# A change to a kernel

A Trainium2 kernel in Tile for eight cores. Each change is traced through the code before it is run; then its result is given, and at the end why.

## The inputs

From the reference program:

~~~python
D_MODEL = 1024
BATCH = 1
SEQ = 256
DEPTH = 2
DEC_BATCH = 1
DEC_SEQ = 512
PAST_LEN = 128
HEAD_DIM = 64
GRID_W = 64
NA_HEADS = 8
NA_WIN_ROWS = 8
NA_WIN_COLS = 16
NA_QCOLS = 16
NA_KCOLS = 32
GQA_Q_HEADS = 8
GQA_KV_HEADS = 2
AXIAL_THETA = 10000.0
DIFF_HEADS = 8
D_FF = 4 * D_MODEL
ROPE_THETA = 10000.0
Q_BLOCK = 128
NORM_EPS = 1e-6
QK_NORM_EPS = 1e-6
SUBLN_EPS = 1e-5
A_WIDTH = NA_HEADS * HEAD_DIM
B_Q_WIDTH = GQA_Q_HEADS * HEAD_DIM
B_KV_WIDTH = GQA_KV_HEADS * HEAD_DIM
EVEN_IN = 3 * A_WIDTH + B_Q_WIDTH + 2 * B_KV_WIDTH
EVEN_OUT = A_WIDTH + B_Q_WIDTH
EVEN_SPLITS = [A_WIDTH, 2 * A_WIDTH, 3 * A_WIDTH, 3 * A_WIDTH + B_Q_WIDTH,
               3 * A_WIDTH + B_Q_WIDTH + B_KV_WIDTH]
DIFF_WIDTH = 2 * DIFF_HEADS * HEAD_DIM
ODD_IN = 3 * DIFF_WIDTH
ODD_SPLITS = [DIFF_WIDTH, 2 * DIFF_WIDTH]
N_EVEN = (DEPTH + 1) // 2
N_ODD = DEPTH // 2
kernel_name = "hybrid_natten_gqa_diffattn_encoder"
_drawn_inputs = setup_float32
def setup_float32(seed: int = 0) -> dict:
    key = jax.random.key(0)
    ks = jax.random.split(key, 24)
    f32 = jnp.float32
    def normal(k, shape, scale):
        return jax.random.normal(k, shape, dtype=f32) * scale
    def gain(k, shape):
        return 1.0 + 0.02 * jax.random.normal(k, shape, dtype=f32)
    return {
        "x_prompt": normal(ks[0], (BATCH, SEQ, D_MODEL), 1.0),
        "x_sample": normal(ks[1], (DEC_BATCH, DEC_SEQ, D_MODEL), 1.0),
        "ln_mix_e": gain(ks[2], (N_EVEN, D_MODEL)),
        "w_in_e": normal(ks[3], (N_EVEN, D_MODEL, EVEN_IN), D_MODEL ** -0.5),
        "rpb": normal(ks[4], (N_EVEN, NA_HEADS, 2 * NA_WIN_ROWS - 1, 2 * NA_WIN_COLS - 1), 0.02),
        "q_norm_b": gain(ks[5], (N_EVEN, HEAD_DIM)),
        "k_norm_b": gain(ks[6], (N_EVEN, HEAD_DIM)),
        "w_out_e": normal(ks[7], (N_EVEN, EVEN_OUT, D_MODEL), EVEN_OUT ** -0.5),
        "ln_mix_o": gain(ks[8], (N_ODD, D_MODEL)),
        "w_in_o": normal(ks[9], (N_ODD, D_MODEL, ODD_IN), D_MODEL ** -0.5),
        "lambda_q1": normal(ks[10], (N_ODD, HEAD_DIM), 0.1),
        "lambda_k1": normal(ks[11], (N_ODD, HEAD_DIM), 0.1),
        "lambda_q2": normal(ks[12], (N_ODD, HEAD_DIM), 0.1),
        "lambda_k2": normal(ks[13], (N_ODD, HEAD_DIM), 0.1),
        "subln_g": gain(ks[14], (N_ODD, 2 * HEAD_DIM)),
        "w_out_o": normal(ks[15], (N_ODD, DIFF_WIDTH, D_MODEL), DIFF_WIDTH ** -0.5),
        "ln_mlp": gain(ks[16], (DEPTH, D_MODEL)),
        "w_up": normal(ks[17], (DEPTH, D_MODEL, D_FF), D_MODEL ** -0.5),
        "w_down": normal(ks[18], (DEPTH, D_FF, D_MODEL), D_FF ** -0.5),
        "ln_f": gain(ks[19], (D_MODEL,)),
    }
def setup_float32(seed=0):
    import zlib
    import numpy as np
    out = dict(_drawn_inputs(seed))
    spreads = {}
    factors = {'ln_mix_e': 8.0,
     'rpb': 8.0,
     'q_norm_b': 8.0,
     'k_norm_b': 8.0,
     'ln_mix_o': 5.414,
     'lambda_q1': 200.0,
     'subln_g': 134.715,
     'ln_f': 22.993,
     'lambda_q2': 64.0,
     'lambda_k2': 30.24,
     'ln_mlp': 3.363}
    for name, (base, spread) in spreads.items():
        noise = np.random.default_rng([zlib.crc32(name.encode()), seed]).standard_normal(out[name].shape)
        drawn = base * np.exp(spread * noise) if base else spread * noise
        out[name] = jnp.asarray(drawn.astype(out[name].dtype))
    for name, factor in factors.items():
        out[name] = (out[name] * factor).astype(out[name].dtype)
    return out
def setup_inputs():
    return {k: jnp.asarray(v).astype(jnp.bfloat16) for k, v in setup_float32(0).items()}
~~~

## The kernel

This version passes the check below. Parts that the changes do not touch are left out, as marked.

~~~python
import math
from contextlib import ExitStack
import ml_dtypes
import numpy as np
import concourse.bass as bass
from concourse import mybir
from concourse.masks import make_identity
AX = ("core_a", "core_b", "hbm")
F32, F16, BF16 = mybir.dt.float32, mybir.dt.float16, mybir.dt.bfloat16
ALU = mybir.AluOpType
ACTF = mybir.ActivationFunctionType
XAX = mybir.AxisListType.X
GROUPS = [list(range(8))]
NEG = -1.0e30
LAM_INIT = 0.8 - 0.6 * math.exp(-0.3)
U_SCALE = 0.125
# ... lines 17 to 27 left out
def _rope_tables():
# ... lines 29 to 33 left out
    s0 = np.concatenate([-np.sin(ar), np.sin(ar), -np.sin(ac), np.sin(ac)], -1)
# ... lines 35 to 37 left out
    s1 = np.concatenate([-np.sin(a1), np.sin(a1)], -1)
# ... lines 39 to 63 left out
        self.name, self.t0, self.nt, self.groups = name, t0, nt, groups
        self.T = nt * 128
# ... lines 66 to 69 left out
        self.name, self.lt = name, lt
        self.cols = slice(128 * lt, 128 * lt + 256)
def kernel(tc, ins, outs):
    nc = tc.nc
    G0, G1, G2 = Group("s0", 0), Group("s1", 2), Group("p", 0)
# ... lines 75 to 78 left out
    N = 32
    with ExitStack() as es:
        cst = es.enter_context(tc.sbuf_pool(name="cst", bufs=1))
        wk = es.enter_context(tc.sbuf_pool(name="wk", bufs=1))
        rot = es.enter_context(tc.sbuf_pool(name="rot", bufs=3))
        nrm = es.enter_context(tc.sbuf_pool(name="nrm", bufs=1))
        dram = es.enter_context(tc.tile_pool(name="dram", bufs=1, space=bass.MemoryType.DRAM))
        psum = es.enter_context(tc.psum_pool(name="psum", bufs=1))
        def bank(shape, dt, tag):
            return psum.tile(shape, dt, name=tag, tag=tag, bufs={"mm": 3, "ml": 2, "tr": 2, "ov": 1}[tag])
        big = es.enter_context(tc.sbuf_pool(name="big", bufs=1))
        def tile(shape, dt, name, tag=None):
            return big.tile(shape, dt, name=name, tag=tag or name)
        nc.scalar.preload_act_table_set("natural_log_exp_and_others")
        pid = nc.sync.partition_id()
        pid_g = nc.gpsimd.partition_id()
        id_b = cst.tile([128, 128], BF16, name="id_b")
        make_identity(nc, id_b[:])
        id_h = cst.tile([128, 128], F16, name="id_h")
        nc.gpsimd.tensor_copy(id_h[:], id_b[:])
# ... lines 99 to 105 stand in the diff
        xs = ins["x_sample"][0].rearrange("(r j c) d -> j r c d", r=8, j=4)
        xp = ins["x_prompt"][0].rearrange("(r j c) d -> j r c d", r=4, j=2)
        def load_x(g):
            g.xt = tile([128, 2, 1024], BF16, f"x_{g.name}")
            for t in range(2):
                nc.sync.dma_start(out=g.xt[:, t], in_=(xs if g.st is SS else xp)[g.lt + t])
        grow = cst.tile([40, 128], BF16, name="grow")
        nc.scalar.dma_start(out=grow[0:8, :], in_=ins["ln_mix_e"][0].rearrange("(a p) -> a p", p=128))
        tab_sb = cst.tile([15, 128], BF16, name="tab_sb")
# ... lines 115 to 117 left out
        win = tile([128, 8, 6, 64], BF16, "win")
# ... lines 119 to 125 left out
        tab0 = tile([128, 2, 6, 64], F32, "tab0")
        nc.sync.dma_start(out=tab0[:], in_=nc.inline_tensor(l0, name="rope0")[:])
        load_x(G1)
        msk = tile([128, 5 * 384 + 128], BF16, "msk")
        nc.sync.dma_start(out=msk[:], in_=nc.inline_tensor(_masks(), name="namask")[:])
        gqk = cst.tile([128, 2, 64], BF16, name="gqk")
# ... lines 132 to 144 left out
        wo, wup, wdn = {}, {}, {}
        wo[0] = cst.tile([128, 8, 1024], BF16, name="wo0", tag="wo")
        for half in range(2):
# ... lines 148 to 154 left out
        wdn[0] = w0[:, 1].rearrange("p (a n) -> p a n", a=4)
        wup[1] = cst.tile([128, 8, 512], BF16, name="wup1")
        wdn[1] = cst.tile([128, 4, 1024], BF16, name="wdn1")
# ... lines 158 to 168 left out
        sub_b = cst.tile([128, 1], BF16, name="sub_b")
# ... lines 170 to 174 left out
        wio = cst.tile([128, 8, 512], BF16, name="wio")
        tab1 = cst.tile([128, 2, 6, 64], F16, name="tab1")
# ... lines 177 to 181 left out
        late = [lambda: nc.sync.dma_start(out=tab1[:], in_=nc.inline_tensor(l1, name="rope1")[:])]
        late += [lambda i=i: load_mlp(1, i // 2, i % 2) for i in range(4)]
        def load_wo1():
            wo[1] = cst.tile([128, 8, 1024], BF16, name="wo1", tag="wo")
            for q in range(4):
                nc.sync.dma_start(out=wo[1][:, 2 * q : 2 * q + 2],
                                  in_=ins["w_out_o"][0].rearrange("(a p) n -> p a n", p=128)[:, 2 * q : 2 * q + 2])
        def paced(dep, n=1):
            for _ in range(min(n, len(late))):
                after(late.pop(0)(), dep, "pace the weight loads")
        for st in streams:
            st.V = tile([128, st.nt, 2, 128], F16, f"V_{st.name}")
            nc.vector.memset(st.V[:], 1.0)
# ... lines 195 to 219 stand in the diff
        def prep_w():
            nc.vector.tensor_scalar(win[:, :, 0], win[:, :, 0], 0.125, None, ALU.mult)
            for kt in range(8):
                gk = gcol[:, kt : kt + 1]
                nc.vector.tensor_scalar(whi[:, kt], win[:, kt, 0:4], gk, None, ALU.mult)
                if kt < 5:
                    nc.vector.scalar_tensor_tensor(wlo[:, kt], win[:, kt, 0:4], gk, whi[:, kt], ALU.mult, ALU.subtract)
                else:
                    wf = rot.tile([128, 4, 64], F32, name="wf")
                    nc.scalar.mul(wf[:], win[:, kt, 0:4], gk)
                    nc.gpsimd.tensor_tensor(wlo[:, kt], wf[:], whi[:, kt], ALU.subtract)
# ... lines 231 to 248 stand in the diff
        def alloc0(st):
            st.qkT = tile([128, 2, 3, st.T], F16, f"qkT_{st.name}")
# ... lines 251 to 261 stand in the diff
                for b in range(2):
                    nc.tensor.transpose(ps[:, b, c], v[:, t, b].rearrange("p a d -> p (a d)"), id_h[:])
                nc.tensor.transpose(ps[0:64, 2, c], v[:, t, 1, 1], id_h[:])
                nc.tensor.transpose(ps[64:128, 2, c], v[:, t, 1, 0], id_h[:])
# ... lines 266 to 299 stand in the diff
            for w in range(2):
                nc.vector.tensor_tensor(t2v[:, :, :, :, w], q1v[:, :, :, :, 1 - w],
# ... lines 302 to 339 stand in the diff
                else:
                    lst = [(k, 128 * i, 128 * i + 128, k == a, k == b - 1) for i, (a, b) in enumerate(rngs) for k in range(a, b)]
                for k, a, b, first, last in lst:
                    nc.tensor.matmul(po[:, a:b], st.V[:, k, head], pT[:, k, 128 * g.lt + a : 128 * g.lt + b], start=first, stop=last)
                vs, zs = (slice(64 * h, 64 * h + 64) for h in (head, 1 - head))
                rz = rot.tile([128, 256], F32, name="rz")
# ... lines 346 to 351 stand in the diff
            f = src.shape[2]
            dst = tile([128, 8, f], F16, name, tag)
            with tc.collective(replica_groups=GROUPS, shared_outs=[dst[:]], sems=1, stream=g.name) as cc:
                (r,) = cc.sems
                inc = cc.remote_dma_broadcast_einops(dst[:], src, remote_sem=r, rearrange="R p S f -> S p R f")
                cc.wait_inc(r, inc, acquire=[dst[:]])
            return dst
        def allgather_h(g, h):
            dst = tile([128, 8, 8, N], F16, f"hall_{g.name}", HALL[g.name])
            with tc.collective(replica_groups=GROUPS, shared_outs=[dst[:]], sems=1, stream=g.name) as cc:
                (r,) = cc.sems
                inc = cc.remote_dma_broadcast_einops(dst[:], h[:], remote_sem=r, repeat="R p a f -> S p a R f")
                cc.wait_inc(r, inc, acquire=[dst[:]])
            return dst[:].rearrange("p a r f -> p a (r f)")
        def allgather(g, src, dt, name, tag):
            p, f = src.shape
            dst = cst.tile([p, 8, f], dt, name=name, tag=tag)
            with tc.collective(replica_groups=GROUPS, shared_outs=[dst[:]], sems=1, stream=g.name) as cc:
                (r,) = cc.sems
                inc = cc.remote_dma_broadcast_einops(dst[:], src, remote_sem=r, repeat="R p f -> S p R f")
                cc.wait_inc(r, inc, acquire=[dst[:]])
# ... lines 373 to 436 stand in the diff
            st.aT = tile([128, st.nt, st.T], F16, f"aT_{st.name}", "xT_s0" if st is SS else "pT0_p")
# ... lines 438 to 504 stand in the diff
            yt = tile([N, 1024], BF16, f"yt_{s}", f"qk_{s}")
            nc.vector.tensor_copy(yt[:], ps[0:N])
            parts = {"p": [(0, 1024, "wmlp0")], "s0": [(0, 1024, "wo")], "s1": [(0, 512, "wup1"), (512, 1024, "wio")]}[s]
            for d0, d1, tag in parts:
                yall = allgather(g, yt[:, d0:d1], BF16, f"yall_{s}{d0}", tag)
                for jj in range(2):
                    src = yall[:, 4 * jj : 4 * jj + 4]
                    if g.st is SS:
                        ov = outs[1][0].rearrange("(q rr j c) d -> j rr c q d", q=4, rr=2, j=4)[g.lt + jj]
                        for rr in range(2):
                            (nc.sync if rr else nc.scalar).dma_start(out=ov[rr][:, :, d0:d1], in_=src[16 * rr : 16 * rr + 16])
# ... lines 516 to 533 stand in the diff
            nc.gpsimd.tensor_tensor(
                bia[:, v0:v1], src.unsqueeze(1).to_broadcast([128, v1 - v0, 384]),
# ... lines 536 to 551 stand in the diff
        nc.vector.reduce_sum(lsum[:], lprod[:], axis=XAX)
        lex = cst.tile([128, 2], F32, name="lex")
        nc.scalar.activation(lex[:], lsum[:], ACTF.Exp)
        lam = cst.tile([128, 8], F32, name="lam")
        nc.vector.scalar_tensor_tensor(lam[:, 0:1], lex[:, 0:1], LAM_INIT, lex[:, 1:2], ALU.add, ALU.subtract)
        nc.vector.scalar_tensor_tensor(lam[:, 1:2], lam[:, 0:1], -1.0, lam[:, 0:1], ALU.mult, ALU.max)
# ... lines 558 to 600 stand in the diff
~~~

## The check

Each version is built for the chip and then run in the instruction-level simulator with its race detector on. The run must end, and the outputs must be finite and agree with the reference within bounds. A version can fail by a data race, a semaphore race, a deadlock, NaN or inf, wrong values, a read of memory that it has not written, or a refusal by the build. The simulator fills memory that was never written with NaN and refuses most reads of bytes that still belong to an earlier tile. Tile gives a tile its slot at its first write; tiles of one tag take their slots in the order in which the code first writes them, while other ready work may be reordered; a deadlock over slots is found when the kernel is built.

## Change 1, to the kernel above

~~~diff
--- before.py
+++ after.py
@@ -99,7 +99,7 @@
         ones = cst.tile([128, 128], BF16, name="ones")
         nc.vector.memset(ones[:], 1.0)
         eps6 = cst.tile([128, 1], F32, name="eps6")
-        nc.vector.memset(eps6[:], 1e-6)
+        nc.vector.memset(eps6[:], 1024e-6)
         def after(inst, dep, reason):
             tc.add_manual_dep(inst.ins, dep.ins.name,
                               mybir.DependencyInfo(mybir.DependencyClass.Sync, mybir.DependencyReason.DATA), reason=reason)
@@ -195,25 +195,20 @@
         gps = bank([128, 1024], BF16, "tr")
         nc.tensor.transpose(gps[:, 0:8], grow[0:8, :], id_b[0:8, 0:8])
         gcol = cst.tile([128, 40], F32, name="gcol")
-        nc.vector.tensor_copy(gcol[:, 0:8], gps[:, 0:8])
-        def rsqrt(out, in_, scale, bias):
-            nc.scalar.activation(out, in_, ACTF.Ln, bias=bias, scale=scale)
+        nc.vector.tensor_scalar(gcol[:, 0:8], gps[:, 0:8], 32.0, None, ALU.mult)
+        mhalf = cst.tile([128, 4], F32, name="mhalf")
+        nc.vector.memset(mhalf[:], -0.5)
+        def rsqrt(out, in_, n, eps):
+            nc.gpsimd.tensor_scalar(out, in_, n * eps, None, ALU.add)
+            nc.gpsimd.tensor_tensor(out, out, mhalf[:, 0 : out.shape[1]], ALU.pow)
+        def rsqrt_ps(out, in_, eps):
+            nc.scalar.activation(out, in_, ACTF.Ln, bias=eps)
             nc.scalar.activation(out, out, ACTF.Exp, scale=-0.5)
-        def rsqrt_fine(out, in_, scale, eps, w, name):
-            v = rot.tile([128, w], F32, name=f"rv{name}")
-            a = rot.tile([128, w], F32, name=f"ra{name}")
-            nc.vector.tensor_scalar(v[:], in_, scale, eps, ALU.mult, ALU.add)
-            rsqrt(out, v[:], 1.0, 0.0)
-            nc.vector.tensor_tensor(a[:], out, out, ALU.mult)
-            nc.vector.scalar_tensor_tensor(a[:], a[:], -0.5, v[:], ALU.mult, ALU.mult)
-            nc.vector.scalar_tensor_tensor(out, a[:], 1.5, out, ALU.add, ALU.mult)
-        evac_turn = [0]
-        def evac(out, in_):
-            evac_turn[0] += 1
-            if evac_turn[0] % 2:
+        def evac(out, in_, on_act):
+            if on_act:
+                nc.scalar.copy(out, in_)
+            else:
                 nc.vector.tensor_copy(out, in_)
-            else:
-                nc.scalar.copy(out, in_)
         whi = tile([128, 8, 4, 64], BF16, "whi")
         wlo = tile([128, 8, 4, 64], BF16, "wlo")
         wv = tile([128, 8, 2, 64], F16, "wv")
@@ -231,18 +226,19 @@
             for kt in range(8):
                 nc.scalar.mul(wv[:, kt], win[:, kt, 4:6], gcol[:, kt : kt + 1])
         def front0(g):
-            xT = tile([128, 8, 256], BF16, f"xT_{g.name}")
+            g.xT = tile([128, 8, 256], BF16, f"xT_{g.name}")
             ss = rot.tile([128, 2], F32, name=f"ss_{g.name}")
-            for t in range(2):
+            def step(t):
                 ps = bank([128, 8, 128], BF16, "ml")
                 for kt in range(8):
                     nc.tensor.transpose(ps[:, kt], g.xt[:, t, 128 * kt : 128 * kt + 128], id_b[:])
-                nc.vector.tensor_copy(xT[:, :, 128 * t : 128 * t + 128], ps[:])
+                evac(g.xT[:, :, 128 * t : 128 * t + 128], ps[:], False)
                 junk = nrm.tile([128, 1024], BF16, name="junk")
                 nc.scalar.activation(junk[:], g.xt[:, t], ACTF.Square, accum_out=ss[:, t : t + 1])
-            g.rr = tile([128, 2], F32, f"rr_{g.name}")
-            rsqrt_fine(g.rr[:], ss[:], 1.0 / 1024, 1e-6, 2, "x")
-            g.xT = xT
+                if t == 1:
+                    g.rr = tile([128, 2], F32, f"rr_{g.name}")
+                    rsqrt(g.rr[:], ss[:], 1024, 1e-6)
+            return [lambda t=t: step(t) for t in range(2)]
         def keep_x(g):
             g.x = wk.tile([128, 8, N], F32, name=f"xr_{g.name}", tag=f"x0_{g.name}")
             nc.gpsimd.tensor_copy(g.x[:], g.xT[:, :, bass.ds(pid_g * N, N)])
@@ -251,11 +247,13 @@
             st.oT = wk.tile([128, st.T], F16, name=f"oT_{st.name}")
         def alloc_p(st):
             st.pT = [tile([128, st.nt, st.T], F16, f"pT{h}_{st.name}", f"xT_s{h}" if st is SS else None) for h in range(2)]
-        def split_t(g, qk, hl, a):
-            v = hl[:, :, 2 * a : 2 * a + 2]
-            q_ = qk[:, :, 2 * a : 2 * a + 2]
+        def split_prep(g, a):
+            v = g.hl[:, :, 2 * a : 2 * a + 2]
+            q_ = g.qk[:, :, 2 * a : 2 * a + 2]
             nc.scalar.copy(v[:, :, :, 0], q_)
             nc.vector.tensor_tensor(v[:, :, :, 1], q_, v[:, :, :, 0], ALU.subtract)
+        def split_t(g, a):
+            v = g.hl[:, :, 2 * a : 2 * a + 2]
             ps = bank([128, 4, 256], F16, "tr")
             for t in range(2):
                 c = slice(128 * t, 128 * t + 128)
@@ -266,34 +264,45 @@
             nc.vector.tensor_copy(g.st.qkT[:, a, :, g.cols], ps[:, 0:3])
         def proj0(g):
             st = g.st
-            qk = tile([128, 2, 4, 64], F32, f"qk_{g.name}")
+            g.qk = tile([128, 2, 4, 64], F32, f"qk_{g.name}")
             sqq = tile([128, 2, 2, 2, 64], F32, f"sqq_{g.name}", f"x_{g.name}")
-            sq, q1 = sqq[:, 0], sqq[:, 1]
-            for t in range(2):
-                ps = bank([128, 512], F32, "mm")
-                for kt in range(8):
+            g.sq, g.q1 = sqq[:, 0], sqq[:, 1]
+            g.hl = tile([128, 2, 4, 2, 64], F16, f"hl_{g.name}", "win" if g.name == "s0" else "hl")
+            cur = {}
+            def qk_step(t, k0):
+                if k0 == 0:
+                    cur[t] = bank([128, 512], F32, "mm")
+                ps = cur[t]
+                for kt in range(k0, k0 + 2):
                     lt = g.xT[:, kt, 128 * t : 128 * t + 128]
                     nc.tensor.matmul(ps[:, 0:256], lt, whi[:, kt].rearrange("p a d -> p (a d)"), start=kt == 0, stop=False)
                     nc.tensor.matmul(ps[:, 0:256], lt, wlo[:, kt].rearrange("p a d -> p (a d)"), start=False, stop=kt == 7)
+            def v_step(t):
+                ps = cur[t]
                 for kt in range(8):
-                    m = nc.tensor.matmul(ps[:, 256:384], g.xT[:, kt, 128 * t : 128 * t + 128],
-                                         wv[:, kt].rearrange("p a d -> p (a d)"), start=kt == 0, stop=kt == 7)
-                nc.scalar.mul(qk[:, t].rearrange("p a d -> p (a d)"), ps[:, 0:256], g.rr[:, t : t + 1])
-                nc.scalar.activation(sq[:, t].rearrange("p a d -> p (a d)"), ps[:, 128:256], ACTF.Square, scale=g.rr[:, t : t + 1])
+                    nc.tensor.matmul(ps[:, 256:384], g.xT[:, kt, 128 * t : 128 * t + 128],
+                                     wv[:, kt].rearrange("p a d -> p (a d)"), start=kt == 0, stop=kt == 7)
+                nc.scalar.mul(g.qk[:, t].rearrange("p a d -> p (a d)"), ps[:, 0:256], g.rr[:, t : t + 1])
+                nc.scalar.activation(g.sq[:, t].rearrange("p a d -> p (a d)"), ps[:, 128:256], ACTF.Square, scale=g.rr[:, t : t + 1])
                 nc.vector.tensor_scalar(
                     st.V[:, g.lt + t].rearrange("p a (b d) -> p (a b) d", b=2)[:, 0:4:3],
                     ps[:, 256:384].rearrange("p (a d) -> p a d", a=2), g.rr[:, t : t + 1], None, ALU.mult)
-            hl = tile([128, 2, 4, 2, 64], F16, f"hl_{g.name}", "win" if g.name == "s0" else "hl")
-            split_t(g, qk, hl, 0)
-            gv = qk[:, :, 2:4]
+                if t == 1:
+                    split_prep(g, 0)
+                    rope0(g)
+                    split_prep(g, 1)
+            return [f for t in range(2) for f in [lambda t=t, k=k: qk_step(t, k) for k in range(0, 8, 2)] + [lambda t=t: v_step(t)]]
+        def rope0(g):
+            sq, q1 = g.sq, g.q1
+            gv = g.qk[:, :, 2:4]
             sm = rot.tile([128, 4], F32, name="sm")
             nc.vector.reduce_sum(sm[:], sq.rearrange("p t a d -> p (t a) d"), axis=XAX)
             rn = rot.tile([128, 2, 2], F32, name="rn")
-            rsqrt_fine(rn[:].rearrange("p t a -> p (t a)"), sm[:], 1.0 / 64, 1e-6, 4, "q")
+            rsqrt(rn[:].rearrange("p t a -> p (t a)"), sm[:], 64, 1e-6)
             for t in range(2):
                 for a in range(2):
                     nc.vector.scalar_tensor_tensor(q1[:, t, a], gv[:, t, a], rn[:, t, a : a + 1], gq32[:, a], ALU.mult, ALU.mult)
-            tl = slice(st.t0 + g.lt, st.t0 + g.lt + 2)
+            tl = slice(g.st.t0 + g.lt, g.st.t0 + g.lt + 2)
             q1v = q1.rearrange("p t a (h g e) -> p t a h g e", h=2, g=2)
             t2v = sq.rearrange("p t a (h g e) -> p t a h g e", h=2, g=2)
             rsv = tab0[:, 1, tl].rearrange("p t (h g e) -> p t h g e", h=2, g=2)
@@ -302,38 +311,39 @@
                                         rsv[:, :, :, w].unsqueeze(2).to_broadcast([128, 2, 2, 2, 16]), ALU.mult)
             nc.vector.tensor_tensor(q1, q1, tab0[:, 0, tl].unsqueeze(2).to_broadcast([128, 2, 2, 64]), ALU.mult)
             nc.vector.tensor_tensor(gv, q1, sq, ALU.add)
-            split_t(g, qk, hl, 1)
-            return m
-        def attn0(g):
+        def attn0(g, head):
             st = g.st
             nt = st.nt
-            for head in (0, 1):
-                qT, k1, k2 = (st.qkT[:, head, i] for i in range(3))
-                pT = st.pT[head]
-                rngs = []
-                for j in (g.lt, g.lt + 1):
-                    k0, k9 = (max(0, j - 1), min(4, j + 2)) if head == 0 and nt == 4 else (0, nt)
-                    rngs.append((k0, k9))
-                    n = 128 * (k9 - k0)
-                    qs = qT[:, 128 * j : 128 * j + 128]
-                    ks = slice(128 * k0, 128 * k9)
-                    ps = bank([128, 512], F32, "mm")
-                    nc.tensor.matmul(ps[:, 0:n], qs, k1[:, ks], start=True, stop=False)
-                    nc.tensor.matmul(ps[:, 0:n], qs, k2[:, ks], start=False, stop=head == 1)
-                    if head == 0:
-                        b = (bia_s[:, (0, 1, 1, 2)[j], k0 - j + 1 : k9 - j + 1] if nt == 4
-                             else bia_p[:, j, 1 - j : 3 - j])
-                        for q in range(k9 - k0):
-                            nc.tensor.matmul(ps[:, 128 * q : 128 * q + 128], msk[:, 1920:2048], b[:, q],
-                                             start=False, stop=q == k9 - k0 - 1)
-                    nm = rot.tile([128, 1], F32, name="nm")
-                    nc.vector.reduce_max(nm[:], ps[:, 0:n], axis=XAX, negate=True)
-                    e = rot.tile([128, 512], F16, name="e")
-                    nc.scalar.activation(e[:, 0:n], ps[:, 0:n], ACTF.Exp, bias=nm[:])
-                    pt = bank([128, 4, 128], F16, "tr")
+            qT, k1, k2 = (st.qkT[:, head, i] for i in range(3))
+            pT = st.pT[head]
+            rngs = [(max(0, j - 1), min(4, j + 2)) if head == 0 and nt == 4 else (0, nt) for j in (g.lt, g.lt + 1)]
+            es_ = [None, None]
+            def scores(i):
+                j, (k0, k9) = g.lt + i, rngs[i]
+                n = 128 * (k9 - k0)
+                qs = qT[:, 128 * j : 128 * j + 128]
+                ks = slice(128 * k0, 128 * k9)
+                ps = bank([128, 512], F32, "mm")
+                nc.tensor.matmul(ps[:, 0:n], qs, k1[:, ks], start=True, stop=False)
+                nc.tensor.matmul(ps[:, 0:n], qs, k2[:, ks], start=False, stop=head == 1)
+                if head == 0:
+                    b = (bia_s[:, (0, 1, 1, 2)[j], k0 - j + 1 : k9 - j + 1] if nt == 4
+                         else bia_p[:, j, 1 - j : 3 - j])
                     for q in range(k9 - k0):
-                        nc.tensor.transpose(pt[:, q], e[:, 128 * q : 128 * q + 128], id_h[:])
-                    evac(pT[:, k0:k9, 128 * j : 128 * j + 128], pt[:, 0 : k9 - k0])
+                        nc.tensor.matmul(ps[:, 128 * q : 128 * q + 128], msk[:, 1920:2048], b[:, q],
+                                         start=False, stop=q == k9 - k0 - 1)
+                nm = rot.tile([128, 1], F32, name="nm")
+                nc.vector.reduce_max(nm[:], ps[:, 0:n], axis=XAX, negate=True)
+                e = rot.tile([128, 512], F16, name="e")
+                nc.scalar.activation(e[:, 0:n], ps[:, 0:n], ACTF.Exp, bias=nm[:])
+                es_[i] = e
+            def transp(i):
+                j, (k0, k9) = g.lt + i, rngs[i]
+                pt = bank([128, 4, 128], F16, "tr")
+                for q in range(k9 - k0):
+                    nc.tensor.transpose(pt[:, q], es_[i][:, 128 * q : 128 * q + 128], id_h[:])
+                evac(pT[:, k0:k9, 128 * j : 128 * j + 128], pt[:, 0 : k9 - k0], head == 1)
+            def pv():
                 po = bank([128, 256], F32, "ov")
                 if rngs[0] == rngs[1]:
                     lst = [(k, 0, 256, k == 0, k == nt - 1) for k in range(nt)]
@@ -346,6 +356,7 @@
                 nc.scalar.activation(rz[vs], po[zs], ACTF.Ln)
                 nc.scalar.activation(rz[vs], rz[vs], ACTF.Exp, scale=-1.0)
                 nc.vector.tensor_tensor(st.oT[vs, g.cols], po[vs], rz[vs], ALU.mult)
+            return [lambda: scores(0), lambda: scores(1), lambda: transp(0), lambda: transp(1), pv]
         HALL = {"p": "xT_p", "s0": "whi", "s1": "qkT_s"}
         RX = {"p": "win", "s0": "wlo", "s1": "msk"}
         def alltoall(g, src, name, tag):
@@ -373,64 +384,82 @@
             return dst
         def flat(t):
             return t[:].rearrange("p a f -> p (a f)")
-        def norm_cols(g, gidx, dt):
+        def norm_cols(g, gidx, dt, then):
             s, x = g.name, g.x
             sq = nrm.tile([128, 8, N], BF16, name=f"nsq_{s}")
             nc.scalar.activation(sq[:], x[:], ACTF.Square)
             xg = nrm.tile([128, 8, N], F32, name=f"nxg_{s}")
             nc.vector.tensor_tensor(xg[:], x[:], gcol[:, 8 * gidx : 8 * gidx + 8].unsqueeze(2).to_broadcast([128, 8, N]), ALU.mult)
-            ps = bank([128, 256], F32, "ml")
-            for kt in range(8):
-                nc.tensor.matmul(ps[:, 0:N], ones[:], sq[:, kt], start=kt == 0, stop=kt == 7)
-            r = rot.tile([128, N], F32, name=f"nr_{s}")
-            rsqrt(r[:], ps[:, 0:N], 1.0 / 1024, eps6[:])
-            h = nrm.tile([128, 8, N], dt, name=f"nh_{s}")
-            nc.vector.tensor_tensor(h[:], xg[:], r[:].unsqueeze(1).to_broadcast([128, 8, N]), ALU.mult)
-            return h
+            def step():
+                ps = bank([128, 256], F32, "ml")
+                for kt in range(8):
+                    nc.tensor.matmul(ps[:, 0:N], ones[:], sq[:, kt], start=kt == 0, stop=kt == 7)
+                r = rot.tile([128, N], F32, name=f"nr_{s}")
+                rsqrt_ps(r[:], ps[:, 0:N], eps6[:])
+                h = nrm.tile([128, 8, N], dt, name=f"nh_{s}")
+                nc.vector.tensor_tensor(h[:], xg[:], r[:].unsqueeze(1).to_broadcast([128, 8, N]), ALU.mult)
+                then(h)
+            return step
+        def send_h(g):
+            def then(h):
+                g.hall = allgather_h(g, h)
+            return then
         def send_o(g):
             g.orx = alltoall(g, g.st.oT[:, g.cols].rearrange("p (s f) -> p s f", s=8), f"orx_{g.name}", None)
         def out_proj(g, L):
-            s, orx = g.name, g.orx
-            ps = bank([128, 512], F32, "ml")
-            for dt in range(8):
-                for r in range(8):
-                    nc.tensor.matmul(ps[:, N * dt : N * dt + N], wo[L][:, r, 128 * dt : 128 * dt + 128], orx[:, r],
-                                     start=r == 0, stop=r == 7)
-            x1 = wk.tile([128, 8, N], F32, name=f"xm{L}_{s}", tag=f"x1_{s}")
-            nc.vector.tensor_tensor(flat(x1), flat(g.x), ps[:, 0:256], ALU.add)
-            g.x = x1
-            g.hall = allgather_h(g, norm_cols(g, 2 + L, F16))
+            s = g.name
+            def step():
+                ps = bank([128, 512], F32, "ov")
+                for dt in range(8):
+                    for r in range(8):
+                        nc.tensor.matmul(ps[:, N * dt : N * dt + N], wo[L][:, r, 128 * dt : 128 * dt + 128], g.orx[:, r],
+                                         start=r == 0, stop=r == 7)
+                x1 = wk.tile([128, 8, N], F32, name=f"xm{L}_{s}", tag=f"x1_{s}")
+                nc.vector.tensor_tensor(flat(x1), flat(g.x), ps[:, 0:256], ALU.add)
+                g.x = x1
+                g.norm = norm_cols(g, 2 + L, F16, send_h(g))
+            return [step, lambda: g.norm()]
         def mlp(g, L):
             s = g.name
-            u = tile([128, 4, 256], F16, f"u_{s}", f"qk_{s}")
-            for ft in range(4):
-                ps = bank([128, 512], F32, "ml")
-                for kt in range(8):
+            cur = {}
+            def up(ft, half):
+                if half == 0:
+                    cur[ft] = bank([128, 512], F32, "ml")
+                    if ft == 0:
+                        cur["u"] = tile([128, 4, 256], F16, f"u_{s}", f"qk_{s}")
+                ps, u = cur[ft], cur["u"]
+                for kt in range(4 * half, 4 * half + 4):
                     m = nc.tensor.matmul(ps[:, 0:256], wup[L][:, kt, 128 * ft : 128 * ft + 128], g.hall[:, kt],
                                          start=kt == 0, stop=kt == 7)
-                if L == 0 and ft in (0, 2):
-                    paced(m, 2 if len(late) == 5 else 1)
-                rl = rot.tile([128, 256], F16, name="rl")
-                nc.scalar.activation(rl[:], ps[:, 0:256], ACTF.Relu, scale=U_SCALE)
-                nc.vector.tensor_tensor(u[:, ft], rl[:], rl[:], ALU.mult)
-            part = tile([128, 8, 8, N], F16, f"part_{s}", f"x_{s}")
-            for dt in range(8):
+                if half:
+                    if L == 0 and ft in (0, 2):
+                        paced(m, 2 if len(late) == 5 else 1)
+                    rl = rot.tile([128, 256], F16, name="rl")
+                    nc.scalar.activation(rl[:], ps[:, 0:256], ACTF.Relu, scale=U_SCALE)
+                    nc.vector.tensor_tensor(u[:, ft], rl[:], rl[:], ALU.mult)
+            def down(dt):
+                if dt == 0:
+                    cur["p"] = tile([128, 8, 8, N], F16, f"part_{s}", f"x_{s}")
+                part = cur["p"]
                 ps = bank([128, 512], F32, "ml")
                 for ft in range(4):
-                    m = nc.tensor.matmul(ps[:, 0:256], wdn[L][:, ft, 128 * dt : 128 * dt + 128], u[:, ft],
-                                         start=ft == 0, stop=ft == 3)
-                evac(part[:, :, dt], ps[:, 0:256].rearrange("p (s f) -> p s f", s=8))
-            g.rx = alltoall(g, part[:].rearrange("p s a f -> p s (a f)"), f"rx_{s}", RX[s])
+                    nc.tensor.matmul(ps[:, 0:256], wdn[L][:, ft, 128 * dt : 128 * dt + 128], cur["u"][:, ft],
+                                     start=ft == 0, stop=ft == 3)
+                evac(part[:, :, dt], ps[:, 0:256].rearrange("p (s f) -> p s f", s=8), dt % 2)
+                if dt == 7:
+                    g.rx = alltoall(g, part[:].rearrange("p s a f -> p s (a f)"), f"rx_{s}", RX[s])
+            return [lambda f=f, h=h: up(f, h) for f in range(4) for h in range(2)] + [lambda d=d: down(d) for d in range(8)]
         def mlp_sum(g, L):
             s = g.name
-            ps = bank([128, 512], F32, "ml")
-            for r in range(8):
-                nc.tensor.matmul(ps[:, 0:256], id_h[:], g.rx[:, r], start=r == 0, stop=r == 7)
-            x2 = wk.tile([128, 8, N], F32, name=f"xd{L}_{s}", tag=f"x0_{s}")
-            nc.vector.scalar_tensor_tensor(flat(x2), ps[:, 0:256], 1.0 / U_SCALE**2, flat(g.x), ALU.mult, ALU.add)
-            g.x = x2
-            if L == 0:
-                g.hall = allgather_h(g, norm_cols(g, 1, F16))
+            def step():
+                ps = bank([128, 512], F32, "ov")
+                for r in range(8):
+                    nc.tensor.matmul(ps[:, 0:256], id_h[:], g.rx[:, r], start=r == 0, stop=r == 7)
+                x2 = wk.tile([128, 8, N], F32, name=f"xd{L}_{s}", tag=f"x0_{s}")
+                nc.vector.scalar_tensor_tensor(flat(x2), ps[:, 0:256], 1.0 / U_SCALE**2, flat(g.x), ALU.mult, ALU.add)
+                g.x = x2
+                g.norm = norm_cols(g, 1, F16, send_h(g)) if L == 0 else norm_cols(g, 4, BF16, lambda y: setattr(g, "y", y))
+            return [step, lambda: g.norm()]
         def alloc1(st):
             st.V1 = tile([128, st.nt, 128], F16, f"V1_{st.name}", f"V_{st.name}")
             st.q1T = tile([128, 2, st.T], F16, f"q1T_{st.name}")
@@ -438,67 +467,82 @@
             st.oT = wk.tile([128, st.T], F16, name=f"oT1_{st.name}", tag=f"oT_{st.name}")
         def proj1(g):
             st, s = g.st, g.name
-            hall = g.hall
-            w3 = tile([128, 3, 2, 4, 64], F16, f"qk1_{s}", {"p": "tab0", "s0": "q3_s0", "s1": "q3_s1"}[s])
-            qk, t1, t2 = (w3[:, i] for i in range(3))
-            for t in range(2):
-                ps = bank([128, 512], F32, "mm")
-                for kt in range(8):
-                    nc.tensor.matmul(ps[:, 0:384], hall[:, kt, 128 * t : 128 * t + 128], wio[:, kt, 0:384], start=kt == 0, stop=kt == 7)
-                nc.scalar.copy(qk[:, t].rearrange("p a d -> p (a d)"), ps[:, 0:256])
-                nc.vector.tensor_copy(st.V1[:, g.lt + t], ps[:, 256:384])
-            tl = slice(st.t0 + g.lt, st.t0 + g.lt + 2)
-            nc.vector.tensor_tensor(t1, qk, tab1[:, 0, tl].unsqueeze(2).to_broadcast([128, 2, 4, 64]), ALU.mult)
-            for a, b in ((0, 32), (32, 0)):
-                nc.vector.tensor_tensor(t2[:, :, :, a : a + 32], qk[:, :, :, b : b + 32],
-                                        tab1[:, 1, tl, a : a + 32].unsqueeze(2).to_broadcast([128, 2, 4, 32]), ALU.mult)
-            nc.vector.tensor_tensor(t1, t1, t2, ALU.add)
-            ps = bank([128, 2, 256], F16, "tr")
-            for w in range(2):
-                for t in range(2):
-                    nc.tensor.transpose(ps[:, w, 128 * t : 128 * t + 128],
-                                        t1[:, t, 2 * w : 2 * w + 2].rearrange("p a d -> p (a d)"), id_h[:])
-            nc.vector.tensor_copy(st.q1T[:, :, g.cols], ps[:])
+            cur = {}
+            def mm(t, half):
+                if half == 0:
+                    cur[t] = bank([128, 512], F32, "mm")
+                    if t == 0:
+                        cur["w"] = tile([128, 3, 2, 4, 64], F16, f"qk1_{s}", {"p": "tab0", "s0": "q3_s0", "s1": "q3_s1"}[s])
+                ps = cur[t]
+                for kt in range(4 * half, 4 * half + 4):
+                    nc.tensor.matmul(ps[:, 0:384], g.hall[:, kt, 128 * t : 128 * t + 128], wio[:, kt, 0:384], start=kt == 0, stop=kt == 7)
+                if half:
+                    qk, t1, t2 = (cur["w"][:, i] for i in range(3))
+                    nc.scalar.copy(qk[:, t].rearrange("p a d -> p (a d)"), ps[:, 0:256])
+                    nc.vector.tensor_copy(st.V1[:, g.lt + t], ps[:, 256:384])
+                    if t == 1:
+                        tl = slice(st.t0 + g.lt, st.t0 + g.lt + 2)
+                        nc.vector.tensor_tensor(t1, qk, tab1[:, 0, tl].unsqueeze(2).to_broadcast([128, 2, 4, 64]), ALU.mult)
+                        for a, b in ((0, 32), (32, 0)):
+                            nc.vector.tensor_tensor(t2[:, :, :, a : a + 32], qk[:, :, :, b : b + 32],
+                                                    tab1[:, 1, tl, a : a + 32].unsqueeze(2).to_broadcast([128, 2, 4, 32]), ALU.mult)
+                        nc.vector.tensor_tensor(t1, t1, t2, ALU.add)
+            def transp():
+                t1 = cur["w"][:, 1]
+                ps = bank([128, 2, 256], F16, "tr")
+                for w in range(2):
+                    for t in range(2):
+                        nc.tensor.transpose(ps[:, w, 128 * t : 128 * t + 128],
+                                            t1[:, t, 2 * w : 2 * w + 2].rearrange("p a d -> p (a d)"), id_h[:])
+                nc.vector.tensor_copy(st.q1T[:, :, g.cols], ps[:])
+            return [lambda t=t, h=h: mm(t, h) for t in range(2) for h in range(2)] + [transp]
         def attn1(g):
-            st, s = g.st, g.name
-            nt, T, aT = st.nt, st.T, st.aT
-            if True:
-                for j in (g.lt, g.lt + 1):
-                    z = rot.tile([128, 4], F32, name="z1")
-                    e = []
+            st = g.st
+            nt, T = st.nt, st.T
+            cur = {}
+            def scores(i):
+                j = g.lt + i
+                z = rot.tile([128, 4], F32, name="z1")
+                e = []
+                for c in range(2):
+                    ps = bank([128, 512], F32, "mm")
+                    cs = slice(64 * c, 64 * c + 64)
+                    nc.tensor.matmul(ps[:, 0:T], st.q1T[cs, 0, 128 * j : 128 * j + 128], st.q1T[cs, 1], start=True, stop=True)
+                    nm = rot.tile([128, 1], F32, name="nm")
+                    nc.vector.reduce_max(nm[:], ps[:, 0:T], axis=XAX, negate=True)
+                    ec = rot.tile([128, 512], F16, name=f"e{c}")
+                    nc.scalar.activation(ec[:, 0:T], ps[:, 0:T], ACTF.Exp, bias=nm[:], accum_out=z[:, c : c + 1])
+                    e.append(ec)
+                nc.vector.reciprocal(z[:, 2:4], z[:, 0:2])
+                nc.vector.tensor_tensor(z[:, 0:2], z[:, 2:4], lam[:, 3:5], ALU.mult)
+                dg = rot.tile([128, 2, 128], F16, name="dg")
+                for c in range(2):
+                    nc.vector.tensor_scalar(dg[:, c], id_h[:], z[:, c : c + 1], None, ALU.mult)
+                cur[i] = e, dg
+            def transp(i):
+                j, (e, dg) = g.lt + i, cur[i]
+                pt = bank([128, 4, 128], F32, "tr")
+                for q in range(nt):
                     for c in range(2):
-                        ps = bank([128, 512], F32, "mm")
-                        cs = slice(64 * c, 64 * c + 64)
-                        nc.tensor.matmul(ps[:, 0:T], st.q1T[cs, 0, 128 * j : 128 * j + 128], st.q1T[cs, 1], start=True, stop=True)
-                        nm = rot.tile([128, 1], F32, name="nm")
-                        nc.vector.reduce_max(nm[:], ps[:, 0:T], axis=XAX, negate=True)
-                        nc.vector.tensor_scalar(nm[:], nm[:], 0.125, None, ALU.mult)
-                        ec = rot.tile([128, 512], F16, name=f"e{c}")
-                        nc.scalar.activation(ec[:, 0:T], ps[:, 0:T], ACTF.Exp, bias=nm[:], scale=0.125, accum_out=z[:, c : c + 1])
-                        e.append(ec)
-                    nc.vector.reciprocal(z[:, 2:4], z[:, 0:2])
-                    nc.vector.tensor_tensor(z[:, 0:2], z[:, 2:4], lam[:, 3:5], ALU.mult)
-                    dg = rot.tile([128, 2, 128], F16, name="dg")
-                    for c in range(2):
-                        nc.vector.tensor_scalar(dg[:, c], id_h[:], z[:, c : c + 1], None, ALU.mult)
-                    pt = bank([128, 4, 128], F32, "tr")
-                    for q in range(nt):
-                        for c in range(2):
-                            nc.tensor.matmul(pt[:, q], e[c][:, 128 * q : 128 * q + 128], dg[:, c], start=c == 0, stop=c == 1)
-                    evac(aT[:, :, 128 * j : 128 * j + 128], pt[:, 0:nt])
-                po = bank([128, 256], F32, "ov")
+                        nc.tensor.matmul(pt[:, q], e[c][:, 128 * q : 128 * q + 128], dg[:, c], start=c == 0, stop=c == 1)
+                evac(st.aT[:, :, 128 * j : 128 * j + 128], pt[:, 0:nt], True)
+            def pv():
+                po = cur["o"] = bank([128, 256], F32, "ov")
                 for k in range(nt):
-                    nc.tensor.matmul(po[:], st.V1[:, k], aT[:, k, g.cols], start=k == 0, stop=k == nt - 1)
-                sq = rot.tile([128, 256], BF16, name="osq")
+                    nc.tensor.matmul(po[:], st.V1[:, k], st.aT[:, k, g.cols], start=k == 0, stop=k == nt - 1)
+                sq = cur["sq"] = rot.tile([128, 256], BF16, name="osq")
                 nc.scalar.activation(sq[:], po[:], ACTF.Square)
+            def norm():
                 pss = bank([128, 256], F32, "ml")
-                nc.tensor.matmul(pss[:], ones[:], sq[:], start=True, stop=True)
+                nc.tensor.matmul(pss[:], ones[:], cur["sq"][:], start=True, stop=True)
                 r = rot.tile([128, 256], F32, name="or")
-                rsqrt(r[:], pss[:], 1.0 / 128, lam[:, 5:6])
-                nc.vector.scalar_tensor_tensor(st.oT[:, g.cols], po[:], subg[:], r[:], ALU.mult, ALU.mult)
+                rsqrt_ps(r[:], pss[:], lam[:, 5:6])
+                nc.vector.scalar_tensor_tensor(st.oT[:, g.cols], cur["o"][:], subg[:], r[:], ALU.mult, ALU.mult)
+                send_o(g)
+            return [lambda: scores(0), lambda: scores(1), lambda: transp(0), lambda: transp(1), pv, norm]
         def finish(g):
             s = g.name
-            y = norm_cols(g, 4, BF16)
+            y = g.y
             ps = bank([128, 1024], BF16, "tr")
             for kt in range(8):
                 nc.tensor.transpose(ps[0:N, 128 * kt : 128 * kt + 128], y[:, kt], id_b[:])
@@ -516,18 +560,25 @@
                     else:
                         ov = outs[0][0].rearrange("(r j c) d -> j c r d", r=4, j=2)[jj]
                         (nc.sync if jj else nc.scalar).dma_start(out=ov, in_=src)
-        front0(G2)
+        es.enter_context(tc.manual_schedule(engines={mybir.EngineType.PE}))
+        def run(*steps):
+            for q, n in steps:
+                for _ in range(n):
+                    q.pop(0)()
+        P, A, B = G2, G0, G1
+        fP, fA, fB = front0(P), front0(A), front0(B)
+        run((fP, 2))
         prep_w()
         gq32 = cst.tile([128, 2, 64], F32, name="gq32")
-        nc.vector.tensor_scalar(gq32[:, 0], gqk[:, 0], 0.125, None, ALU.mult)
-        nc.vector.tensor_copy(gq32[:, 1], gqk[:, 1])
+        nc.vector.tensor_copy(gq32[:, 0], gqk[:, 0])
+        nc.vector.tensor_scalar(gq32[:, 1], gqk[:, 1], 8.0, None, ALU.mult)
         alloc0(PP)
         alloc_p(PP)
         alloc0(SS)
-        front0(G0)
-        proj0(G2)
-        keep_x(G2)
-        front0(G1)
+        run((fA, 2))
+        p = proj0(P)
+        run((p, 10))
+        keep_x(P)
         bia = tile([128, 5, 384], BF16, "bia")
         for v0, v1 in ((3, 5), (0, 3)):
             src = braw[:, 0:384] if v0 < 3 else braw[:, 384:768]
@@ -536,16 +587,29 @@
                 msk[:, 384 * v0 : 384 * v1].rearrange("p (v c) -> p v c", c=384), ALU.add)
         bia_s = bia[:, 0:3].rearrange("p v (r d c) -> p v d r c", r=8, d=3)
         bia_p = bia[:, 3:5].rearrange("p v (r d c) -> p v d r c", r=4, d=3)
-        proj0(G0)
-        keep_x(G0)
-        attn0(G2)
-        send_o(G2)
-        proj0(G1)
-        keep_x(G1)
+        run((fB, 2))
+        a = proj0(A)
+        n, q = attn0(P, 0), attn0(P, 1)
+        run((a, 3))
+        split_t(P, 0)
+        run((a, 3), (n, 2), (a, 3))
+        split_t(P, 1)
+        run((n, 2), (a, 1))
+        keep_x(A)
+        b = proj0(B)
+        run((q, 2), (n, 1), (b, 2))
+        split_t(A, 0)
+        run((b, 1), (q, 2), (b, 1), (q, 1))
+        send_o(P)
+        run((b, 4))
+        split_t(A, 1)
+        run((b, 2))
+        keep_x(B)
         alloc_p(SS)
         gps2 = bank([128, 1024], BF16, "tr")
         nc.tensor.transpose(gps2[:, 0:32], grow2[:], id_b[0:32, 0:32])
-        nc.vector.tensor_copy(gcol[:, 8:40], gps2[:, 0:32])
+        nc.vector.tensor_scalar(gcol[:, 8:40], gps2[:, 0:32], 32.0, None, ALU.mult)
+        nc.gpsimd.tensor_scalar(wio[:, :, 0:128], wio[:, :, 0:128], 0.125, None, ALU.mult)
         lprod = cst.tile([128, 2, 64], F32, name="lprod")
         nc.gpsimd.tensor_tensor(lprod[:], lamv[:, 0::2], lamv[:, 1::2], ALU.mult)
         lsum = cst.tile([128, 2], F32, name="lsum")
@@ -558,43 +622,43 @@
         nc.vector.tensor_scalar(lam[:, 2:3], lam[:, 1:2], 1.0, None, ALU.max)
         nc.vector.reciprocal(lam[:, 3:4], lam[:, 2:3])
         nc.vector.scalar_tensor_tensor(lam[:, 4:5], lam[:, 0:1], -1.0, lam[:, 3:4], ALU.mult, ALU.mult)
-        nc.vector.scalar_tensor_tensor(lam[:, 5:6], lam[:, 3:4], 1e-5, lam[:, 3:4], ALU.mult, ALU.mult)
+        nc.vector.scalar_tensor_tensor(lam[:, 5:6], lam[:, 3:4], 128e-5, lam[:, 3:4], ALU.mult, ALU.mult)
         subg = cst.tile([128, 1], F32, name="subg")
-        nc.vector.tensor_scalar(subg[:], sub_b[:], 1.0 - LAM_INIT, None, ALU.mult)
-        out_proj(G2, 0)
-        attn0(G0)
-        send_o(G0)
-        attn0(G1)
-        send_o(G1)
-        mlp(G2, 0)
-        out_proj(G0, 0)
-        out_proj(G1, 0)
+        nc.vector.tensor_scalar(subg[:], sub_b[:], (1.0 - LAM_INIT) * 128**0.5, None, ALU.mult)
+        an, ag, bn, bg = attn0(A, 0), attn0(A, 1), attn0(B, 0), attn0(B, 1)
+        o = out_proj(P, 0)
+        run((an, 1))
+        split_t(B, 0)
+        run((an, 1), (o, 1), (bn, 2), (an, 2), (o, 1), (an, 1), (bn, 2))
+        split_t(B, 1)
+        run((bn, 1), (ag, 2))
+        m = mlp(P, 0)
+        run((m, 1), (bg, 1), (ag, 1), (m, 1), (ag, 1), (m, 1), (ag, 1))
+        send_o(A)
+        run((m, 1), (bg, 1), (m, 1), (bg, 1), (m, 1), (bg, 1), (m, 1), (bg, 1))
+        send_o(B)
+        o, o2 = out_proj(A, 0), out_proj(B, 0)
+        run((m, 1), (o, 1), (m, 2), (o, 1), (m, 1), (o2, 1), (m, 2), (o2, 1), (m, 3))
         load_wo1()
-        mlp_sum(G2, 0)
-        mlp(G0, 0)
+        ma, mb, sp = mlp(A, 0), mlp(B, 0), mlp_sum(P, 0)
+        run((ma, 5), (sp, 1), (ma, 2), (sp, 1), (ma, 9))
         alloc1(PP)
-        proj1(G2)
-        mlp(G1, 0)
-        mlp_sum(G0, 0)
-        attn1(G2)
-        send_o(G2)
-        mlp_sum(G1, 0)
+        pp, ap, sa = proj1(P), attn1(P), mlp_sum(A, 0)
+        run((mb, 1), (pp, 4), (mb, 3), (sa, 1), (pp, 1), (mb, 2), (sa, 1), (ap, 1), (mb, 2), (ap, 1), (mb, 1), (ap, 1), (mb, 1),
+            (ap, 1), (mb, 2), (ap, 1), (mb, 1), (ap, 1), (mb, 3))
         alloc1(SS)
-        proj1(G0)
-        out_proj(G2, 1)
-        proj1(G1)
-        attn1(G0)
-        send_o(G0)
-        mlp(G2, 1)
-        attn1(G1)
-        send_o(G1)
-        out_proj(G0, 1)
-        mlp_sum(G2, 1)
-        out_proj(G1, 1)
-        mlp(G0, 1)
-        finish(G2)
-        mlp(G1, 1)
-        mlp_sum(G0, 1)
-        finish(G0)
-        mlp_sum(G1, 1)
-        finish(G1)
+        op, pa, pb, sb, mp = out_proj(P, 1), proj1(A), proj1(B), mlp_sum(B, 0), mlp(P, 1)
+        run((op, 1), (pa, 2), (op, 1), (pa, 2), (sb, 1), (pa, 1), (mp, 2), (sb, 1), (mp, 5), (pb, 4), (mp, 1), (pb, 1))
+        aa, ab = attn1(A), attn1(B)
+        run((aa, 1), (mp, 1), (aa, 1), (mp, 1), (aa, 1), (ab, 1), (mp, 1), (aa, 1), (mp, 1), (aa, 1), (ab, 1), (mp, 1), (aa, 1),
+            (ab, 1), (mp, 1), (ab, 1), (mp, 1), (ab, 1))
+        oa, ob, sp = out_proj(A, 1), out_proj(B, 1), mlp_sum(P, 1)
+        run((ab, 1), (oa, 1), (mp, 1), (oa, 1), (ob, 1), (sp, 1), (ob, 1), (sp, 1))
+        ma, mb, sa, sb = mlp(A, 1), mlp(B, 1), mlp_sum(A, 1), mlp_sum(B, 1)
+        run((ma, 8))
+        finish(P)
+        run((ma, 8), (mb, 6), (sa, 1), (mb, 2), (sa, 1), (mb, 3))
+        finish(A)
+        run((mb, 5), (sb, 2))
+        finish(B)
+        assert not any((fP, fA, fB, p, a, b, n, q, an, ag, bn, bg, m, pp, ap, aa, ab, ma, mb, sa, sb, sp, mp, oa, ob))
~~~

### Trace

1. The diff in order.
 - `eps6` becomes 1024e-6.
 - `gcol[:, 0:8]` gains a factor 32. A new `mhalf` [128,4] and a GpSimd `rsqrt` using `ALU.pow` appear, `rsqrt_ps` runs on ScalarE, `rsqrt_fine` goes, and `evac` takes its engine as an argument.
 - `front0`, `proj0`, `attn0`, `mlp`, `proj1`, `attn1`, `out_proj` and `mlp_sum` become step lists, and `norm_cols` returns one step. `split_t` is split into `split_prep` and `split_t`, and `rope0` is pulled out.
 - `out_proj` and `mlp_sum` move from bank tag "ml" to "ov" (one slot).
 - `gq32`, `gcol[:, 8:40]`, `wio[:, :, 0:128]`, `lam[:, 5:6]` and `subg` are rescaled.
 - The tail becomes `run(...)` under `manual_schedule` for PE, ended by an assert.

2. Do the scales cancel? The row norm was (ss/1024+1e-6)^-0.5; `rsqrt(g.rr[:], ss[:], 1024, 1e-6)` gives (ss+1024e-6)^-0.5, smaller by 32. `gcol` columns 0..7 carry 32 into `whi`, `wlo` and `wv`, and each projection evacuation multiplies by `g.rr`. `keep_x` reads raw `g.xT`. For `norm_cols`, `eps6` is 1024e-6 and columns 8..39 also carry 32. Equal.

3. Q/K norm: `rsqrt(..., 64, 1e-6)` is smaller by 8. `gq32[:, 0]` was gain×0.125 and is now gain; `gq32[:, 1]` was gain and is now gain×8. Both match. Sub-norm: pss + 128e-5·l², against pss/128 + 1e-5·l², is smaller by √128, and `subg` gains `128**0.5`. Matches.

4. The 0.125 in `attn1`: the scale left the exp and the max, and `wio[:, :, 0:128]` is multiplied. Are those the query columns? `ps[:, 0:256]` is four 64-wide heads; w=0 takes heads 0 and 1 into `q1T[:, 0]`, the operand indexed by `128 * j`. So they are queries, and rotation is linear. A power of two is exact in bf16. `wio` is first read in `proj1`, later in the code, so Tile orders it; its load is in left-out lines.

5. Engine legality. `ss`, `sm`, `rr`, `rn` and `mhalf` are SBUF tiles, so the GpSimd `rsqrt` touches no PSUM, which the Trainium skill's PSUM page forbids. Shapes: `mhalf[:, 0:2]` against [128,2], and `[:, 0:4]` against [128,4]. `mhalf` is fully memset. The Trainium skill does not say whether GpSimd takes `pow`; this stays a small residual. `rsqrt_ps` reads PSUM on ScalarE, which is allowed, with both eps columns written beforehand.

6. Are step counts right? `p`: two trips of (4 qk + 1 v) = 10. `a`: 3+3+3+1 = 10. `b`: 2+1+1+4+2 = 10. `n`: 2+2+1; `q`: 2+2+1; `an`: 1+1+2+1; `bn`: 2+2+1; `ag`: 2+1+1+1; `bg`: 1+1+1+1+1; all 5. `m`: 3 + 4 + (1+2+1+2+3) = 16. `mb` layer 0: 1+3+2+2+1+1+2+1+3 = 16. `mp`: 2+5+1, then seven, then one = 16. Layer 1: `ma` 8+8; `mb` 6+2+3+5. `ap`, `aa` and `ab` have 6 each. The assert holds.

7. The "ov" slot: could `pv` of `attn1` hold `po` while PE needs another "ov" before `norm`? For P: `pv`, one `mb`, `norm`; `mb` uses "ml". For A: `pv`, `ab` scores, one `mp`, `norm`; these use "mm" and "ml". For B: `pv` ends one run and the next begins `(ab, 1)`, which is `norm`, before `oa`. No "ov" request falls between. In `attn0`, `out_proj` and `mlp_sum` all readers lie in the same step. No cycle.

8. The "mm" tag, three slots: `a` after six steps has t=1 open, then two scores of `n`. Order P0,P1,A0,A1,n0,n1; n1 takes A0's slot, freed by the evacuations of `v_step(0)`, already issued on PE. A1 then closes without a new bank. With `b`, n0/n1/q0/q1 are drained by max and exp before B0 needs one. The "ml" pair: after `(ma, 5)` up(2,0) is open, the next `sp` step is on "ov"; after two more, up(3,0) is open and the norm takes the second slot, freed by ReLU. It closes.

9. Rotating `e`, three slots: PE order an s0, an s1, bn s0, bn s1, an transp0. The fourth `e` waits for the first to be transposed. The matmul of bn s1 writes only PSUM, so PE reaches an transp0 without that fourth `e`. The exp then proceeds. `dg`, `e0` and `e1` have at most two outstanding in aa/ab.

10. Reads before writes across groups. A's head 0, j=0 covers key tiles 0..1, its own. j=1 covers 0..2, and tile 2 comes from `split_t(B, 0)`, which stands between the two steps. Head 1 reads all four tiles and starts after `split_t(B, 1)`. For `q1T`, both `pa` and `pb` finish before `aa`. P's head 0 and head 1 scores follow their own `split_t`. V of B is written in `b` before any sample `pv`.

11. Tag reuse. `hl` is shared by P and B: B's first write is `v_step(1)` of `b`, after `split_t(P, 1)`. A's `hl` on "win" follows `prep_w`, and `rx_p` on "win" comes after `split_t(A, 1)`. `pT` of SS on `xT_s*` follows both `keep_x` calls. `hall_s0` on "whi" follows `b`; `hall_s1` on "qkT_s" follows the last `bg` scores. `wo1` loads after both `out_proj` steps; `yall_s0` on "wo" after `ob`; `yall` of B on "wup1" and "wio" after all of `mb`. `yt` follows each `mlp`, and `g.y` is set by the second `mlp_sum` step.

12. Lazy names: `g.orx`, `g.hall`, `g.rx` and `g.norm` are read inside steps. `m` starts after `o` has run twice, which sets `P.hall`. `sb` runs only after `mb` sends `B.rx`; `oa` only after `aa`'s `norm` calls `send_o`. `g.x` is also read at run time. `late` is drained 2,1,1,1 by the layer-0 ups, before layer 1.

13. Accumulation in one bank: the Trainium skill's PSUM page says a `first_mm` clears bits over the whole bank for the written quadrants. In `proj0` the v group starts after the qk group's `stop=kt == 7`, all in one cur[t], and no other step writes that bank between. `out_proj` column groups run one after another. Sums stay intact.

14. Weighing. No count, slot order, scale or first read fails. The riskiest new access is the single "ov" bank held from `pv` to `norm` under fixed PE order; it is closed by `(ab, 1), (oa, 1)` placing `norm` first. What remains is builder acceptance of `pow` on GpSimd. The forecast is a pass.

Verdict before the run: it passes the check (chance of passing: 82 in 100).

### Result

The version passed the check.

## Why change 1 passed

A near version read memory that it had not written, or went out of bounds:

~~~text
concourse.bass_interp.WorkerFailure: Worker process crashed during simulation: 1 (exit code 1), 2 (exit code 1), 3 (exit code 1), 4 (exit code 1), 5 (exit code 1), 6 (exit code 1), 7 (exit code 1), 8 (exit code 1)
Worker 1 raised RuntimeError: Attempt to read data for sbuf tensor gcol_199 (id: 31) accessed memory that's uninitialized
(The other workers' errors are in this exception's `raised`, and on stderr.)
~~~

From that version to this one (the hunks that bear on the fault; 7 others are left out):

~~~diff
--- before.py
+++ after.py
@@ -610,14 +607,7 @@
         keep_x(B)
         alloc_p(SS)
-        an, ag, bn, bg = attn0(A, 0), attn0(A, 1), attn0(B, 0), attn0(B, 1)
-        o = out_proj(P, 0)
-        run((an, 1))
-        split_t(B, 0)
-        run((an, 1), (o, 1), (bn, 2), (an, 2), (o, 1), (an, 1), (bn, 2))
-        split_t(B, 1)
-        run((bn, 1), (ag, 2))
         gps2 = bank([128, 1024], BF16, "tr")
         nc.tensor.transpose(gps2[:, 0:32], grow2[:], id_b[0:32, 0:32])
-        nc.vector.tensor_copy(gcol[:, 8:40], gps2[:, 0:32])
+        nc.vector.tensor_scalar(gcol[:, 8:40], gps2[:, 0:32], 32.0, None, ALU.mult)
         nc.gpsimd.tensor_scalar(wio[:, :, 0:128], wio[:, :, 0:128], 0.125, None, ALU.mult)
         lprod = cst.tile([128, 2, 64], F32, name="lprod")
@@ -633,7 +623,14 @@
         nc.vector.reciprocal(lam[:, 3:4], lam[:, 2:3])
         nc.vector.scalar_tensor_tensor(lam[:, 4:5], lam[:, 0:1], -1.0, lam[:, 3:4], ALU.mult, ALU.mult)
-        nc.vector.scalar_tensor_tensor(lam[:, 5:6], lam[:, 3:4], 1e-5, lam[:, 3:4], ALU.mult, ALU.mult)
+        nc.vector.scalar_tensor_tensor(lam[:, 5:6], lam[:, 3:4], 128e-5, lam[:, 3:4], ALU.mult, ALU.mult)
         subg = cst.tile([128, 1], F32, name="subg")
-        nc.vector.tensor_scalar(subg[:], sub_b[:], 1.0 - LAM_INIT, None, ALU.mult)
+        nc.vector.tensor_scalar(subg[:], sub_b[:], (1.0 - LAM_INIT) * 128**0.5, None, ALU.mult)
+        an, ag, bn, bg = attn0(A, 0), attn0(A, 1), attn0(B, 0), attn0(B, 1)
+        o = out_proj(P, 0)
+        run((an, 1))
+        split_t(B, 0)
+        run((an, 1), (o, 1), (bn, 2), (an, 2), (o, 1), (an, 1), (bn, 2))
+        split_t(B, 1)
+        run((bn, 1), (ag, 2))
         m = mlp(P, 0)
         run((m, 1), (bg, 1), (ag, 1), (m, 1), (ag, 1), (m, 1), (ag, 1))
~~~

The easiest place to break was the gain tile. `gcol` is [128, 40]: columns 0..7 are written early from `gps`, columns 8..39 only by `nc.vector.tensor_scalar(gcol[:, 8:40], gps2[:, 0:32], 32.0, None, ALU.mult)`. The first reader of the late columns is the first step of `out_proj(P, 0)`: `norm_cols(g, 2 + L, ...)` with L=0 reads `gcol[:, 16:24]` for `nxg_p`.

The `norm_cols` call sits in the first `out_proj` step, run by the first `(o, 1)`. Here `o = out_proj(P, 0)` and its `run` stand after the `gps2` transpose and the copy, so the read follows the write in code order and Tile records the dependency.

The near version ran `an`, `o` and `bn` before `gps2`. Its first `(o, 1)` emitted the read of `gcol` with no earlier writer of those columns, and the simulator said "sbuf tensor gcol_199 ... uninitialized". The message names only the tensor; the columns follow from the code. The rule comes from the code and the message: a read is ordered only behind writes traced before it.

The rescaled norms also hold: 32, 8 and √128 return through `gcol`, `gq32` and `subg`.

The trace in hindsight. The forecast was right. Steps 2 and 3 decided the scales and step 12 the lazy names, but the trace never tested that the write of `gcol[:, 8:40]` precedes the first `norm_cols`; step 2 only said "columns 8..39 also carry 32". That is the place the near version broke.

Step 12 holds in "`oa` only after `aa`'s `norm` calls `send_o`": `aa` ends before `oa`. Step 8 holds in "n1 takes A0's slot": the banks run P0, P1, A0, A1, n0, n1, and with three slots n1 follows A0. Step 8 says more than the code ensures where it has q0 and q1 drained before B0 needs a bank: B0 needs only one bank besides those of q0 and q1; the exps have read n0 and n1 before `n`'s transposes, and A1's bank is freed by the evacuations of `a`'s `v_step(1)`, so its conclusion stands. No step's conclusion is false.

The result settles step 5's doubt on GpSimd `pow` for build and simulator; the chip was not run. Step 4 rested on left-out lines for the load of `wio`.

To carry over. When straight-line calls become steps run from lists, find for each slice of a tile written in parts the statement that writes it, and check that it is traced before the first read of that slice.
